# A change to a kernel

A Trainium2 kernel in raw Bass. Each change is traced through the code before it is run; then its result is given, and at the end why.

## The inputs

From the reference program:

~~~python
D_MODEL = 1024
BATCH = 1
SEQ = 2048
DEPTH = 1
DEC_BATCH = 8
DEC_SEQ = 8
PAST_LEN = 1024
PAGE_SIZE = 128
DILATED_GROUPS = ((128, 1), (512, 4), (2048, 16))
N_GROUPS = 3
HEADS_PER_GROUP = 4
HEAD_DIM_A = 64
N_HEADS_A = N_GROUPS * HEADS_PER_GROUP
WIDTH_A = N_HEADS_A * HEAD_DIM_A
STEPS_BACK = 128
A_BLOCK = 128
N_HEADS_B = 6
HEAD_DIM_B = 128
WIDTH_B = N_HEADS_B * HEAD_DIM_B
CONV_WIDTH = 4
CONV_DIM = 3 * WIDTH_B
GDN_CHUNK = 64
COL_QA = 0
COL_KA = COL_QA + WIDTH_A
COL_VA = COL_KA + WIDTH_A
COL_ZA = COL_VA + WIDTH_A
COL_QKVB = COL_ZA + WIDTH_A
COL_ZB = COL_QKVB + CONV_DIM
COL_AB = COL_ZB + WIDTH_B
COL_BB = COL_AB + N_HEADS_B
COL_GA = COL_BB + N_HEADS_B
COL_GB = COL_GA + D_MODEL
IN_WIDTH = COL_GB + D_MODEL
DEEPNORM_ALPHA = (2 * DEPTH) ** 0.25
DEEPNORM_BETA = (8 * DEPTH) ** -0.25
LN_EPS = 1e-5
RMS_EPS = 1e-6
kernel_name = 'dilated_swa_gated_deltanet_hybrid_step'
_drawn_inputs = setup_inputs
def setup_inputs(seed: int = 0) -> dict:
    key = jax.random.key(seed)
    ks = jax.random.split(key, 21)
    f32 = jnp.float32
    nrm = lambda k, shape, s: jax.random.normal(k, shape, f32) * s
    win_len = [min(w, PAST_LEN) for (w, _) in DILATED_GROUPS]
    win_shape = lambda L: (DEPTH, DEC_BATCH, L, 2, HEADS_PER_GROUP, HEAD_DIM_A)
    dt = jnp.exp(jax.random.uniform(ks[14], (DEPTH, N_HEADS_B), f32, np.log(1e-3), np.log(1e-1)))
    return {
        'x_prompt': nrm(ks[0], (BATCH, SEQ, D_MODEL), 1.0),
        'x_sample': nrm(ks[1], (DEC_BATCH, DEC_SEQ, D_MODEL), 1.0),
        'c_prompt': nrm(ks[2], (BATCH, D_MODEL), 1.0),
        'c_sample': nrm(ks[3], (DEC_BATCH, D_MODEL), 1.0),
        'cache_win1': nrm(ks[4], win_shape(win_len[0]), 1.0),
        'cache_win2': nrm(ks[5], win_shape(win_len[1]), 1.0),
        'cache_win3': nrm(ks[6], win_shape(win_len[2]), 1.0),
        'state_gdn': nrm(ks[7], (DEPTH, DEC_BATCH, N_HEADS_B, HEAD_DIM_B, HEAD_DIM_B), 0.2),
        'state_conv': nrm(ks[8], (DEPTH, DEC_BATCH, CONV_WIDTH - 1, CONV_DIM), 1.0),
        'w_ada': nrm(ks[9], (DEPTH, D_MODEL, 3 * D_MODEL), 0.5 * D_MODEL ** -0.5),
        'b_ada': nrm(ks[10], (DEPTH, 3 * D_MODEL), 0.01),
        'w_in': nrm(ks[11], (DEPTH, D_MODEL, IN_WIDTH), D_MODEL ** -0.5),
        'conv_w': nrm(ks[12], (DEPTH, CONV_WIDTH, CONV_DIM), CONV_WIDTH ** -0.5),
        'a_log': jnp.log(jax.random.uniform(ks[13], (DEPTH, N_HEADS_B), f32, 1.0, 16.0)),
        'dt_bias': dt + jnp.log(-jnp.expm1(-dt)),
        'gdn_norm': 1.0 + nrm(ks[15], (DEPTH, HEAD_DIM_B), 0.02),
        'w_out_a': nrm(ks[16], (DEPTH, WIDTH_A, D_MODEL), WIDTH_A ** -0.5),
        'w_out_b': nrm(ks[17], (DEPTH, WIDTH_B, D_MODEL), WIDTH_B ** -0.5),
        'w_o': nrm(ks[18], (DEPTH, D_MODEL, D_MODEL), DEEPNORM_BETA * D_MODEL ** -0.5),
        'ln_g': 1.0 + nrm(ks[19], (DEPTH, D_MODEL), 0.02),
        'ln_b': nrm(ks[20], (DEPTH, D_MODEL), 0.02),
    }
def setup_inputs(seed=0):
    import zlib
    import numpy as np
    out = dict(_drawn_inputs(seed))
    spreads = {}
    factors = {'cache_win1': 8.0,
     'cache_win2': 8.0,
     'cache_win3': 8.0,
     'gdn_norm': 8.0,
     'w_out_a': 4.192,
     'ln_g': 2.839,
     'ln_b': 2.949}
    for name, (base, spread) in spreads.items():
        noise = np.random.default_rng([zlib.crc32(name.encode()), seed]).standard_normal(out[name].shape)
        drawn = base * np.exp(spread * noise) if base else spread * noise
        out[name] = __import__('jax').numpy.asarray(drawn.astype(out[name].dtype))
    for name, factor in factors.items():
        out[name] = (out[name] * factor).astype(out[name].dtype)
    return out
~~~

## The kernel

This version passes the check below. Parts that the changes do not touch are left out, as marked.

~~~python
from contextlib import ExitStack
import numpy as np
import concourse.bass as bass
from concourse import mybir
F32 = mybir.dt.float32
F32R = mybir.dt.float32r
ALU = mybir.AluOpType
ACT = mybir.ActivationFunctionType
AX = mybir.AxisListType
P = 128
D = 1024
KT = D // P
SEQ = 2048
NSEQ, TS = 8, 8
SAMP = NSEQ * TS
# ... lines 16 to 18 left out
NG = len(GROUPS)
HPG, DH = 4, 64
GW = HPG * DH
WA = NG * GW
NHB, DB = 6, 128
# ... lines 24 to 32 left out
NBLK = SEQ // P
# ... lines 34 to 39 left out
EXT = TAPS - 1 + TS
# ... lines 41 to 54 left out
SS = SAMP // 2
HS = NSEQ // 2
# ... lines 57 to 69 left out
S_PRE, S_SAMP = TAPS - 1, TAPS - 1 + PT
S_W = S_SAMP + NSEQ * EXT
def modulate_and_project(nc, t, sc, ab, g_last, head):
    with ExitStack() as ctx:
        sb = lambda name, shape, dt=F32, where=ctx: where.enter_context(nc.sbuf_tensor(name, shape, dt))
        sem = t["sem"]
# ... lines 76 to 112 left out
        c_sb, b_ss, ident = sb("ada_c", [P, KT, NC]), sb("ada_b_ss", [P, 2 * KT]), sb("ada_ident", [P, P])
        mods = sb("ada_mods", [P, 2 * KT, NC])
        bank = [ctx.enter_context(nc.psum_tensor(f"ps_f{b}", [P, 512], F32)) for b in range(8)]
        SETS, D_BANK, N_BANK = (bank[0:3], bank[3:6]), bank[6], bank[7]
# ... lines 117 to 119 left out
        cleared, silu_done, ada_done, row_put, turned, mod_ready = (sem(n) for n in ("ada_cleared", "silu_done", "ada_done", "ada_row_put", "ada_turned", "mod_ready"))
        of = lambda name, keys: {k: sem(f"{name}_{k[0]}_{k[1]}") for k in keys}
        READ = [(s, m) for s in range(2) for m in ("11", "12", "21", "22")] + [(0, "21v")]
# ... lines 123 to 515 left out
        def _(dve):
# ... lines 517 to 521 left out
            def weigh(q, name):
                b11, b21, b12, b22 = sources(q)
                dve.wait_ge(raw_in[q % 2], 16 * (q // 2 + 1))
                if name == "T1":
                    dve.wait_ge(w_lo_done[0], q + 1)
                    put(dve.tensor_tensor(b11, b12, b11, ALU.subtract), T1)
                elif name == "T3":
                    dve.wait_ge(T1, q + 1)
                    put(dve.tensor_tensor(b12, b22, b12, ALU.subtract), T3)
                elif name == "T2":
                    dve.wait_ge(T1, q + 1)
                    if q:
                        dve.wait_ge(full[3], units(q - 1))
                    if q == NPAIR:
                        wait_value(dve, len(VB) - 1)
                    put(dve.tensor_tensor(w_sum[:, :], b22, b11, ALU.subtract), T2)
                else:
                    dve.wait_ge(w_lo_done[1], q + 1)
                    dve.wait_ge(T2, q + 1)
                    put(dve.tensor_tensor(b21, b21, w_sum[:, :], ALU.subtract), N4)
# ... lines 542 to 580 left out
            def add(q, u, h, j):
# ... lines 582 to 600 left out
                if m < n:
                    left, right = left[:, m:n], right[:, m:n]
                    if is_conv(q):
                        dst = x[:, S_SAMP:S_W].rearrange("p (s e) -> p s e", e=EXT)[:, HS * h:HS * (h + 1), S_PRE:]
                        left, right = (y.rearrange("p (s e) -> p s e", e=TS) for y in (left, right))
                    else:
                        dst = x[:, S_SAMP + SS * h:S_SAMP + SS * (h + 1)]
# ... lines 608 to 780 left out
        def _(pool):
# ... lines 782 to 787 left out
            def store(q):
                s, n = of_pass(q), SPAN[of_pass(q)]
                dst = t[dict(q="q_d", k="k_T", z="z_d", g="g_d")[kind(q)]]
# ... lines 791 to 835 left out
PAIR = 2 * DH
NP_ = HPG // 2
NPT = NG * NP_
MASKED = -1.0e30
HEAD = 4 * P
def first_pair(nc, t, scope):
    sb = lambda name, shape, where=scope: where.enter_context(nc.sbuf_tensor(name, shape, F32))
    pair = dict(causal_T=sb("causal_T", [P, P]), sub_w=sb("sub_w0", [NSUB, SUB // 2, SUB]))
    with ExitStack() as early:
        pair.update(tri=sb("tri_incl", [P, 2, P], early), same=sb("same", [P, 2, P], early), norm_rows=sb("norm_in", [NHB * NBLK, 2, P], early))
# ... lines 846 to 852 stand in the diff
def system_blocks(t, c, UA, s):
    rows = lambda a: slice(SUB * a, SUB * (a + 1))
# ... lines 855 to 860 left out
def eliminate(dve, u, w, prod, step, p, i):
    n, m, done = i // 2 + 1, PIVOTS - i, SUB_STEPS * p + steps_before(i)
    sets = [slice(s, n, 2) for s in range(min(n, 2))]
    for s, rows in enumerate(sets):
# ... lines 865 to 867 left out
        dve.tensor_tensor(prod[:, rows, 0:m], u[:, i:i + 1, i + 1:].broadcast_to(some), w[:, rows, i:i + 1].broadcast_to(some), ALU.mult).then_inc(step, 1)
# ... lines 869 to 871 left out
def head_places(nc, coef_shape):
# ... lines 873 to 877 left out
        head.update(bias=sb("bias_p", [P, NG, HPG, 2 * P]), ident=sb("ident_a", [P, P]))
    head.update(qk_in=nc.alloc_semaphore(name="head_qk_in"), v_in=nc.alloc_semaphore(name="head_v_in"),
# ... lines 880 to 887 left out
def sample_inputs(nc, t, scope, pair, first):
    sb = lambda where, name, shape: where.enter_context(nc.sbuf_tensor(name, shape, F32))
    with ExitStack() as early:
        pair.update(UA=sb(early, "UA_first", [P, 2, NHB, 2, P]), G_in=sb(early, "G_first", [P, 2, NHB, P]),
                    ET=sb(early, "ET_first", [P, 2, NHB, P]), xkq=sb(early, "xkq_first", [P, 4, NHB, 2, P]),
                    xv=sb(early, "xv_first", [P, 2, NHB, P]))
    late = dict(kc=sb(scope, "kc", [P, NSEQ, NP_, CACHED]), q_in=sb(scope, "q_s", [P, NPT, SAMP]),
                k_new=sb(scope, "k_new", [P, NPT, SAMP]), v_new=sb(scope, "v_new", [SAMP, NG, GW]),
                bias=sb(scope, "bias_s", [P, 2, KEYS]), ident=sb(scope, "ident_s", [P, P]),
                q_bd=sb(scope, "q_bd_s", [P, NPT, NSEQ, HPG, TS]))
    late.update(dt_b=sb(scope, "dt_b", [P, NHB]), a_log=sb(scope, "a_log", [P, NHB]))
    words = lambda x: int(np.prod(x.shape[1:]))
    sb(scope, "first_rest", [P, sum(words(first[name]) for name in ('q', 'k', 'v')) - sum(map(words, late.values()))])
    sem = t["sem"]
    late.update(k_in=[sem(f"kc_in{a}") for a in range(2)], small_in=sem("small_in_s"), put=sem("q_put_s"))
    return late
def attend_prompt(nc, t, first, late, pair, g_last):
    with ExitStack() as ctx:
        sb = lambda name, shape, dt=F32: ctx.enter_context(nc.sbuf_tensor(name, shape, dt))
        pb = lambda name, shape: ctx.enter_context(nc.psum_tensor(name, shape, F32))
        sem = t["sem"]
# ... lines 909 to 914 left out
        bias, ident = first["bias"], first["ident"]
# ... lines 916 to 918 left out
        probs_T = sb("probs_T", [P, NP_, 4, P])
# ... lines 920 to 923 left out
        ps_t = [pb(f"ps_t{p}", [P, 4, P]) for p in range(NP_)]
        ps_o = pb("ps_o", [P, NP_, P])
# ... lines 926 to 934 left out
        t_full = [sem(f"t_full{p}") for p in range(NP_)]
        t_read = [sem(f"t_read{p}") for p in range(NP_)]
        row_stored = [sem(f"row_stored{g}") for g in range(NG)]
        stats_stored = sem("stats_stored")
        late.update(rows_out=row_stored, stats_out=stats_stored)
# ... lines 940 to 1041 left out
        def _(pool):
# ... lines 1043 to 1046 left out
            for p in range(NP_):
                for h in range(2):
                    half = slice(DH * h, DH * (h + 1))
# ... lines 1050 to 1054 left out
        def _(pe):
            pe.wait_ge(first_in[0], 32)
            def score(x):
                for p in range(NP_):
                    if x.after(1):
                        pe.wait_ge(s_read[p], 2 * x.u)
                    for h in range(2):
                        half = slice(DH * h, DH * (h + 1))
# ... lines 1063 to 1076 left out
            def weigh(x):
                if x.after(1):
                    pe.wait_ge(o_read, x.u)
                for p in range(NP_):
                    pe.wait_ge(t_read[p], x.u + 1)
                    for b in range(x.kb):
                        for h in range(2):
                            v = v_sb[x.g][:, x.b - (x.kb - 1) + b, DH * (2 * p + h):DH * (2 * p + h + 1)]
                            last = pe.matmul(ps_o[DH * h:DH * (h + 1), p, :], v, probs_T[:, p, 2 * h + b, :],
                                             start=b == 0, stop=b == x.kb - 1, tile_position=(0, DH * h))
                last.then_inc(o_full, 1)
# ... lines 1088 to 1106 left out
        def turn(eng, copy, p, x):
# ... lines 1108 to 1110 left out
            src, dst = ps_t[p][:, :, :], probs_T[:, p, :, :]
            if x.kb == 1:
                src, dst = ps_t[p][:, 0:4:2, :], probs_T[:, p, 0:4:2, :]
            copy(dst, src).then_inc(t_read[p], 1)
        @block.vector
        def _(dve):
            dve.wait_ge(g_last, 32)
            dve.wait_ge(bias0_in, 16)
            def maxima(x):
                for p in range(NP_):
                    dve.wait_ge(s_full[p], x.u + 1)
                    if x.after(2):
                        dve.wait_ge(exp_done[p], 2 * (x.u - 1))
                    if x.after(1):
                        dve.wait_ge(stat_put, x.u)
                    dve.memset(turnstile[:, p:p + 1], 0.0)
                    for h in range(2):
                        head = 2 * p + h
                        off = 2 * P - P * x.kb
                        dve.tensor_tensor_reduce(out=scores[:, x.slot, p, h, 0:P * x.kb], in0=ps_s[p][h][:, 0:P * x.kb],
                                                 in1=bias[:, x.g, head, off:], scale=DH ** -0.5, scalar=-3.0e38, op0=ALU.add,
                                                 op1=ALU.max, accum_out=top[:, head:head + 1]).then_inc(s_read[p], 1)
                for p in range(NP_):
                    dve.wait_ge(s_read[p], 2 * (x.u + 1))
                dve.tensor_scalar(neg[:, x.slot, :], top[:, :], -1.0, None, ALU.mult).then_inc(neg_put, 1)
                dve.tensor_scalar(stats[:, x.g, x.b:x.b + 1, 0:HPG], top[:, :].unsqueeze(1), -1.0, None,
                                  ALU.mult).then_inc(stat_put, 1)
# ... lines 1138 to 1155 left out
        def _(act):
            def exps(x):
                act.wait_ge(neg_put, x.u + 1)
                for p in range(NP_):
                    if x.after(2):
                        act.wait_ge(t_full[p], x.u - 1)
                    for h in range(2):
                        head = 2 * p + h
                        act.activation(probs[:, x.slot, p, h, 0:P * x.kb], scores[:, x.slot, p, h, 0:P * x.kb], ACT.Exp,
                                       bias=neg[:, x.slot, head:head + 1],
                                       accum_out=stats[:, x.g, x.b:x.b + 1, HPG + head]).then_inc(exp_done[p], 1)
            def step(nxt, now, prev):
                if prev:
                    turn(act, lambda o, i: act.activation(o, i, ACT.Copy), 1, prev)
# ... lines 1170 to 1173 left out
KT_C = CACHED // P
HALF = NSEQ // 2
QR = HPG * TS
NEWC = NG * SAMP
BANKS = [P + NEWC, KEPT[1]] + [512] * (KEPT[2] // 512)
# ... lines 1179 to 1184 stand in the diff
        sb = lambda name, shape, dt=F32: ctx.enter_context(nc.sbuf_tensor(name, shape, dt))
        pb = lambda name, shape: ctx.enter_context(nc.psum_tensor(name, shape, F32))
        sem = t["sem"]
        kc, k_new, v_new, bias, ident, q_bd = (late[n] for n in ("kc", "k_new", "v_new", "bias", "ident", "q_bd"))
        k_in, small_in, q_put = late["k_in"], late["small_in"], late["put"]
        vc = sb("vc", [P, NSEQ, KT_C, GW])
        probs = sb("probs_s", [P, KEYS])
        probs_T = sb("probs_T_s", [P, KT_C, P])
        new_T = sb("new_T_s", [SAMP, NG, P])
# ... lines 1194 to 1197 left out
        att = sb("att_s", [P, NPT, SAMP])
        o_rows = sb("o_rows_s", [P, WA])
        dt_b, a_log, tri, same, rows = late["dt_b"], late["a_log"], pair["tri"], pair["same"], pair["norm_rows"]
# ... lines 1201 to 1204 left out
        UA, G_in, ET, xkq = (pair[n] for n in ("UA", "G_in", "ET", "xkq"))
        gram, masked, G_used, E_done, u_out = (pair[n] for n in ("gram", "masked", "G_used", "E_done", "u_out"))
        g_c = sb("g_c", [P, NBLK, NHB])
        ps_s = [pb(f"ps_ss{b}", [P, 512]) for b in range(len(BANKS))]
        ps_t = [pb(f"ps_st{b}", [P, 4, P]) for b in range(2)]
        ps_o = pb("ps_so", [P, 2 * 512])
        ps_g = pb("ps_G", [P, 512])
# ... lines 1212 to 1218 stand in the diff
        row_put, row_out = sem("g_row_put"), sem("g_row_out")
        W = NHB * NBLK
        AT_SS = 2 * NB * NHB
# ... lines 1222 to 1227 stand in the diff
        over = lambda s: s.unsqueeze(1).broadcast_to([P, NB, NHB])
        block = ctx.enter_context(nc.Block(name="attend_samples"))
        ROUNDS = [list(range(r, min(r + 4, KT_C))) for r in range(0, KT_C, 4)] + ["new"]
# ... lines 1231 to 1234 left out
        def _(sp):
# ... lines 1236 to 1240 left out
            sp.wait_ge(scored, 1)
            load_kq(0), load_kq(1)
            for c in range(2):
                sp.wait_ge(masked, 3 * c + 3)
                for dst, src in system_blocks(t, c, UA[:, c], 0):
                    sp.dma_start(dst, src).then_inc(u_out[0], 16)
            for s in range(2):
                sp.wait_ge(u_out[s], 64)
            sp.dma_start(pair["sub_u"][0:NSUB // 2], system_of(t, 0)).then_inc(pair["sub_in"][0], 16)
            sp.wait_ge(scored, 2)
# ... lines 1251 to 1262 stand in the diff
            pool.wait_ge(late["stats_out"], 16 * 6)
            for g in range(NG):
                pool.wait_ge(late["rows_out"][g], 16 * 4)
            for s in range(HALF):
# ... lines 1267 to 1276 stand in the diff
                pool.wait_ge(masked, 3 * c + 3)
                for dst, src in system_blocks(t, c, UA[:, c], 1):
                    pool.dma_start(dst, src).then_inc(u_out[1], 16)
            for s in range(2):
                pool.wait_ge(u_out[s], 64)
            pool.dma_start(pair["sub_u"][NSUB // 2:], system_of(t, 0)).then_inc(pair["sub_in"][1], 16)
        @block.tensor
        def _(pe):
            pe.wait_ge(q_put, 1 + 4 * NG)
            def score(a):
                pe.wait_ge(k_in[a], 16 * HALF)
# ... lines 1288 to 1301 left out
                last.then_inc(scored, 1)
            def turn(a):
                pe.wait_ge(softened, a + 1)
                if a:
                    pe.wait_ge(att_put, 4)
                for r, tiles in enumerate(ROUNDS):
                    u = len(ROUNDS) * a + r
                    if u >= 2:
# ... lines 1310 to 1315 stand in the diff
                    else:
# ... lines 1317 to 1323 stand in the diff
                    pe.wait_ge(o_put, 1)
                for g in range(NG):
                    cols = slice(GW * g, GW * (g + 1))
                    pe.matmul(ps_o[:, cols], new_T[:, g, :], v_new[:, g, :], start=True, stop=False)
                    for k in range(tile0[g], tile0[g + 1]):
# ... lines 1329 to 1336 stand in the diff
                for p in range(NP_):
                    for g in range(NG):
                        at = GW * g + PAIR * p
                        last = pe.transpose(ps_t[p][:, g, :], o_rows[:, at:at + PAIR], ident[:, :])
                last.then_inc(o_turned, 1)
            def turn_norms():
                pe.wait_ge(norm_in, 16 * NHB)
                for z in range(2):
                    last = pe.transpose(ss[:, z].rearrange("p f b -> p (f b)"), rows[:, z, :], ident[0:W, 0:W])
                last.then_inc(turned_norms, 1)
            def add_up():
                pe.wait_ge(loaded, 64)
                pe.wait_ge(v, 5)
                for n, m in enumerate((tri, same)):
                    pe.matmul(sums(n, *prompt).rearrange("p (b h) -> p b h", h=NHB), m[:, 0, :], c["g"][:, 0:NBLK], start=True, stop=True)
# ... lines 1352 to 1357 stand in the diff
                    if c:
                        pe.wait_ge(masked, u + 1)
                    else:
                        pe.wait_ge(maxed, 2)
                    for h in (2 * u, 2 * u + 1):
                        last = pe.matmul(ps_s[u][:, 256 * (h % 2):256 * (h % 2 + 1)], xkq[:, c, h, 0, :],
                                         xkq[:, c, h, :, :].rearrange("p a n -> p (a n)"), start=True, stop=True)
                    last.then_inc(gram, 1)
            score(0)
            add_up()
            turn_norms()
# ... lines 1369 to 1376 stand in the diff
            turn_back(1)
        @block.vector
        def _(dve):
            n = [0]
            def link(ins):
                n[0] += 1
                ins.then_inc(chain, 1)
                dve.wait_ge(chain, n[0])
            def maxima(a):
                dve.wait_ge(small_in, 80)
                dve.wait_ge(scored, a + 1)
                if a:
                    dve.wait_ge(t_full, len(ROUNDS))
                at = 0
                for b, w in enumerate(BANKS):
                    ins = dve.tensor_tensor_reduce(out=probs[:, at:at + w], in0=ps_s[b][:, 0:w], in1=bias[:, a, at:at + w],
                                                   scale=1.0, scalar=-3.0e38, op0=ALU.add, op1=ALU.max,
                                                   accum_out=top[:, b:b + 1])
                    at += w
                    if b < len(BANKS) - 1:
                        link(ins)
                ins.then_inc(maxed, 1)
                dve.wait_ge(maxed, a + 1)
                dve.tensor_reduce(neg[:, :], top[:, :], AX.X, ALU.max, negate=True).then_inc(neg_done, 1)
            def shares(a):
# ... lines 1402 to 1431 stand in the diff
                ins.then_inc(v, 1)
                dve.wait_ge(v, l[0])
            def polished(ins):
                m[0] += 1
                ins.then_inc(polish, 1)
# ... lines 1437 to 1443 left out
            def steps_of_g():
# ... lines 1445 to 1449 left out
                dve.tensor_copy(g_c[:, :, :], c["g"][:, 0:NBLK]).then_inc(g_flat, 1)
# ... lines 1451 to 1463 left out
            def sums_of_g():
# ... lines 1465 to 1467 left out
                for rows_, bl in (prompt, sample):
# ... lines 1469 to 1471 left out
                    if bl.start == 0:
                        dve.tensor_tensor(c["log_c_G"][:, bl], log_c[:, 0].rearrange("p h b -> p b h"), G, ALU.subtract)
# ... lines 1474 to 1476 left out
            def products():
                dve.wait_ge(a_done, 8)
# ... lines 1479 to 1488 stand in the diff
                    dve.wait_ge(gram, 3 * c + u + 1)
                    two = slice(2 * u, 2 * u + 2)
                    dve.tensor_tensor(UA[:, c, two], ps_s[u][:, :].rearrange("p (h a n) -> p h a n", h=2, a=2),
                                      ET[:, c, two].unsqueeze(2).broadcast_to([P, 2, 2, P]), ALU.mult).then_inc(masked, 1)
            def solve(piece):
                if piece == 0:
                    for s in range(2):
                        dve.wait_ge(pair["sub_in"][s], 16)
                    dve.wait_ge(pair["sub_ready"], 16)
                for i in range(4 * piece, 4 * piece + 4):
                    eliminate(dve, pair["sub_u"], pair["sub_w"], sub_prod, pair["sub_step"], 0, i)
# ... lines 1500 to 1502 left out
            maxima(0)
            rows_of_G()
# ... lines 1505 to 1520 stand in the diff
            def link(ins):
                n[0] += 1
                ins.then_inc(a_done, 1)
                act.wait_ge(a_done, n[0])
            def exps(a):
# ... lines 1526 to 1528 left out
                act.activation(probs[:, :], probs[:, :], ACT.Exp, bias=neg[:, :], accum_out=den[:, :]).then_inc(exped, 1)
# ... lines 1530 to 1539 left out
            act.activation(rn[:, :], rn[:, :], ACT.Exp, scale=-0.5).then_inc(rough, 1)
# ... lines 1541 to 1544 left out
            act.activation(log_c[:, 1], log_c[:, 0], ACT.Exp, scale=-1.0).then_inc(logged, 1)
            act.wait_ge(v, 11)
            link(act.activation(c["eG"][:, 0:NBLK], c["G"][:, 0:NBLK], ACT.Exp))
            link(act.activation(c["eG"][0:SAMP, NBLK:], c["G"][0:SAMP, NBLK:], ACT.Exp))
            two = coef[:, 0:NBLK, 3:5, :].rearrange("p b c h -> p b (c h)")
            link(act.activation(two, two, ACT.Exp))
            two = coef[0:SAMP, NBLK:, 3:5, :].rearrange("p b c h -> p b (c h)")
            link(act.activation(two, two, ACT.Exp))
# ... lines 1553 to 1563 stand in the diff
class Steps:
    def __init__(self, sem, names):
        self.sem, self.names, self.n = sem, names, 0
    def done(self, ins, name):
        assert self.names[self.n % len(self.names)] == name, (name, self.names[self.n % len(self.names)])
        self.n += 1
        ins.then_inc(self.sem, 1)
    def wait(self, eng, name, i=0):
        eng.wait_ge(self.sem, len(self.names) * i + self.names.index(name) + 1)
    def wait_back(self, eng, name, i):
        if not (isinstance(i, int) and i < 2):
            eng.wait_ge(self.sem, len(self.names) * i + self.names.index(name) + 1 - 2 * len(self.names))
    def wait_last(self, eng, name, i):
        if not (isinstance(i, int) and i == 0):
            eng.wait_ge(self.sem, len(self.names) * i + self.names.index(name) + 1 - len(self.names))
# ... lines 1579 to 1608 left out
    late.update(loaded=t["sem"]("e_loaded"), st_in=t["sem"]("e_state_in"), gate_in=t["sem"]("gate_in"))
# ... lines 1610 to 1640 left out
def delta_prompt(nc, t, coef, late, pair, sc, tail):
    NP2 = NBLK // 2
    with ExitStack() as ctx:
        sb = lambda name, shape, dt=F32: ctx.enter_context(nc.sbuf_tensor(name, shape, dt))
        sem = t["sem"]
# ... lines 1646 to 1648 left out
        ident, causal_T = pair["ident"], pair["causal_T"]
        xkq = [pair["xkq"][:, j] for j in range(4)] + many("xkq", 4, [P, NHB, 2, P])
        xv = [pair["xv"][:, j] for j in range(2)] + many("xv", 2, HW)
        G_in, ET = ([pair[n][:, j] for j in range(2)] for n in ("G_in", "ET"))
        UA = [pair["UA"][:, j] for j in range(2)] + many("UA", 4, [P, NHB, 2, P])
        k_dec, bv = many("k_dec", 4, HW), many("bv", 4, HW)
        TT = many("TT", 2, [P, 2, NHB, P])
# ... lines 1656 to 1658 left out
        S, S_dec, rv, vn, qs, o = sb("S", HW), sb("S_dec", HW), sb("rv", HW), sb("vn", HW), sb("qs", HW), many("o_d", 2, HW)
# ... lines 1660 to 1667 left out
        u_out, sub_in = pair["u_out"], [[pair["sub_in"][s], sem(f"sub_in{s}1")] for s in range(2)]
        sub_out, tt_in = sem("sub_out"), [[sem(f"tt_in{s}{j}") for j in range(2)] for s in range(2)]
        o_out, o_last, s_out = [sem(f"o_out{j}") for j in range(2)], sem("o_last"), sem("s_out")
        late.update(o_out=o_out, o_last=o_last, s_out=s_out)
        G_loaded, sub_ready = pair["G_loaded"], [pair["sub_ready"], sem("sub_ready1")]
        G_used = pair["G_used"]
# ... lines 1674 to 1678 left out
        rv_put, S_put, o_put, faded = sem("rv_put"), sem("S_put"), sem("o_put"), sem("S_faded")
        E_done, kd_put, bv_put, TT32, TT64 = pair["E_done"], sem("kd_put"), sem("bv_put"), sem("TT32"), sem("TT64")
# ... lines 1681 to 1690 left out
        def load_solution(q, p, s):
# ... lines 1692 to 1696 left out
            for a in range(P // SUB):
                dst = TT[p % 2].rearrange("p c h r -> p (c h) r")
# ... lines 1699 to 1796 left out
        def _(pool):
# ... lines 1798 to 1801 left out
            def gates(c):
                pool.wait_ge(G_loaded[c % 2], 16 * (c // 2))
                if c >= 2:
                    pool.wait_ge(masked, 3 * (c - 2) + 3)
                pool.tensor_tensor(ET[c % 2][:, :, :], G_in[c % 2][:, :, :], heads2(causal_T), ALU.add).then_inc(G_used, 1)
# ... lines 1807 to 1842 left out
        def _(pe):
            pe.wait_ge(pair["causal_in"], 32)
            def grams(c, parts=range(3)):
                x = xkq[c % 8]
                if 0 in parts:
                    pe.wait_ge(xkq_in[c % 8], 32 * (c // 8 + 1))
                for u in parts:
                    if c % 2 and u:
                        pe.wait_ge(masked, 3 * (c - 1) + u)
                    elif c >= 2:
                        pe.wait_ge(kd_put if bank_of(c, u) < 2 else bv_put, c - c % 2 - 1)
                    for h in (2 * u, 2 * u + 1):
                        last = pe.matmul(A[bank_of(c, u)][:, 256 * (h % 2):256 * (h % 2 + 1)], x[:, h, 0, :],
                                         x[:, h, :, :].rearrange("p a n -> p (a n)"), start=True, stop=True)
                    last.then_inc(gram, 1)
# ... lines 1858 to 1951 left out
            def outputs(c):
                for z in range(2):
                    pe.wait_ge(vn_put, 2 * c + z + 1)
                    for h in range(3 * z, 3 * z + 3):
                        last = pe.matmul(C[z][:, h % 3, :], k_dec[c % 4][:, h, :], vn[:, h, :], start=True, stop=True)
                    last.then_inc(kv, 1)
                for z in range(2):
                    pe.wait_ge(qs_put, 2 * c + z + 1)
                    for h in range(3 * z, 3 * z + 3):
                        last = pe.matmul(C[2 + z][:, h % 3, :], UA[c % 6][:, h, 1, :], vn[:, h, :], start=True, stop=True)
                    last.then_inc(Av, 1)
            def gates():
                pe.wait_ge(gate_in, 16 * 7)
                pe.wait_ge(kd_put, NBLK - 1)
                for z in range(2):
                    for k in range(KT + 1):
                        for s in range(4):
                            at = slice(P * s, P * (s + 1))
                            lhs, rhs = (sc[:, k, :], w_gate[k][:, 512 * z:512 * (z + 1)]) if k < KT else (late["ones"][0:1, 0:SUB], b_gate[z])
                            last = pe.matmul(A[z][SUB * s:SUB * (s + 1), 0:P], lhs, rhs[:, at], start=k == 0, stop=k == KT,
                                             tile_position=(0, SUB * s))
                last.then_inc(gate_full, 1)
# ... lines 1974 to 2023 left out
        def _(dve):
            def mask(c):
                dve.wait_ge(E_done, c + 1)
                if c >= 6:
                    dve.wait_ge(Av, 2 * (c - 6) + 2)
                    for s in range(2):
                        dve.wait_ge(u_out[s], 32 * (c - 5))
                for u in range(3):
                    dve.wait_ge(gram, 3 * c + u + 1)
                    two = slice(2 * u, 2 * u + 2)
                    dve.tensor_tensor(UA[c % 6][:, two, :, :], A[bank_of(c, u)].rearrange("p (h a n) -> p h a n", h=2, a=2),
                                      ET[c % 2][:, two, :].unsqueeze(2).broadcast_to([P, 2, 2, P]), ALU.mult).then_inc(masked, 1)
            def solve(p, piece):
                u, w = sub_u[p % 2], sub_w[p % 2]
                if piece == 0:
                    for s in range(2):
                        dve.wait_ge(sub_in[s][p % 2], 16 * (p // 2 + 1))
                    dve.wait_ge(sub_ready[p % 2], 16 * (p // 2 + 1))
                for i in range(4 * piece, min(4 * piece + 4, PIVOTS)):
                    eliminate(dve, u, w, sub_prod, sub_step, p, i)
# ... lines 2044 to 2051 left out
                    last = dve.transpose(T[c % 2][r, :, col:col + SUB], x[r, :, r])
                last.then_inc(Td, 1)
            def residual(c):
# ... lines 2055 to 2060 stand in the diff
                        last = dve.scalar_tensor_tensor(out=rv[:, h, :], in0=C[z][:, h % 3, :], scalar=cf("eG", c, h),
                                                        in1=bv[c % 4][:, h, :], op0=ALU.mult, op1=ALU.subtract)
# ... lines 2063 to 2069 left out
            def result(c):
                if c >= 2:
                    dve.wait_ge(o_out[c % 2], 16 * (c // 2))
                for z in range(2):
                    dve.wait_ge(Av, 2 * c + z + 1)
                    dve.tensor_tensor(o[c % 2][:, H3[z], :], C[2 + z][:, 0:3, :], qs[:, H3[z], :], ALU.add).then_inc(o_put, 1)
# ... lines 2076 to 2082 stand in the diff
                    state(c)
                if it == NP2 - 1:
                    first_differences(dve, tail, 1)
                if later(it + 1):
                    solve(it + 1, 5), solve(it + 1, 6), solve(it + 1, 7)
                if later(it + 2):
                    mask(a)
                if has(it):
                    result(c)
                if later(it + 2):
                    mask(a + 1)
# ... lines 2094 to 2111 left out
        def _(act):
# ... lines 2113 to 2159 left out
            def put64(c):
                act.wait_ge(YT64, c + 1)
                act.activation(TT[c // 2 % 2][0:64, c % 2, :, 64:], A[2 * (c % 2) + 1][0:64, 0:384].rearrange("p (h n) -> p h n", n=64),
                               ACT.Copy, scale=-1.0).then_inc(TT64, 1)
            def queries(c):
                for z in range(2):
                    act.wait_ge(qS, 2 * c + z + 1)
                    if c:
                        act.wait_ge(o_put, 2 * (c - 1) + z + 1)
                    for h in range(3 * z, 3 * z + 3):
                        last = act.activation(qs[:, h, :], C[2 + z][:, h % 3, :], ACT.Copy, scale=cf("eG", c, h))
                    last.then_inc(qs_put, 1)
            def fade(c):
                if c == 0:
                    act.wait_ge(zeroed, 2)
                for z in range(2):
                    if c:
                        act.wait_ge(S_put, 2 * (c - 1) + z + 1)
                    for h in range(3 * z, 3 * z + 3):
                        last = act.activation(S_dec[:, h, :], S[:, h, :], ACT.Copy, scale=cf("decay_S", c, h))
                    last.then_inc(faded, 1)
# ... lines 2181 to 2186 stand in the diff
            for it in ITS:
                a, b, c = 2 * (it + 2), 2 * (it + 1), 2 * it
# ... lines 2189 to 2239 left out
def heads2(x):
    return x[:, :].unsqueeze(1).broadcast_to([P, NHB, P])
def delta_samples(nc, t, coef, late, eps_o, tail, s_kept):
    with ExitStack() as ctx:
        sb = lambda name, shape, dt=F32: ctx.enter_context(nc.sbuf_tensor(name, shape, dt))
        pb = lambda name, shape: ctx.enter_context(nc.psum_tensor(name, shape, F32))
        sem = t["sem"]
        R = SAMP
        ident, ones, tri, limit, level0, level0_T, levels, of_seq, in_seq, x, st, loaded = (
            late[n] for n in ("ident", "ones", "tri", "limit", "level0", "level0_T", "levels", "of_seq", "in_seq", "x", "st", "loaded"))
        AT, T, TT = sb("AT_e", [R, NHB, R]), sb("T_e", [R, NHB, R]), sb("TT_e", [R, NHB, R])
# ... lines 2251 to 2266 left out
        bank = [pb(f"ps_e{b}", [P, 512]) for b in range(8)]
# ... lines 2268 to 2289 left out
        pair = lambda z, h: bank[z][R * (h % 2):R * (h % 2 + 1), P * (h // 2):P * (h // 2 + 1)]
# ... lines 2291 to 2451 left out
        def _(dve):
# ... lines 2453 to 2531 left out
            def gated_part(b, k):
# ... lines 2533 to 2535 left out
                for lo, hi in [(4 * k, 4 * k + 4)] if k != 1 else [(4, 6), (6, 8)]:
                    src = of_bank(b, k)[:, lo - 4 * k:hi - 4 * k, :]
                    if hi <= KA:
                        ins = tt(gated_of[b][:, lo:hi, :], src, rows2[:, b, lo:hi, :], ALU.mult)
# ... lines 2540 to 2603 left out
SUP = 256
NSUP = SEQ // SUP
KA = WA // P
FEW = T_ZA + T_ZB
RAW = 2
RING_M = 4
RING_G = 3
NF = D // P
LASTW = SUP + SAMP
# ... lines 2613 to 2616 left out
def first_blocks(nc, t, coef_shape):
    with ExitStack() as early:
# ... lines 2619 to 2621 left out
        first.update(ident=sb("ident_f", [P, P]))
        with ExitStack() as place:
            first["state"] = place.enter_context(nc.sbuf_tensor("state_new0", [P, NSEQ, P], F32))
        first.update(prod=sb("prod", [P, 2, LASTW]), merged=sb("merged", [P, 2, LASTW]),
                     stat=sb("stat_f", [P, 2, NG, NSTAT]), norm=sb("norm_f", [P, 1]))
# ... lines 2627 to 2629 left out
        with ExitStack() as rows:
            first["rows"] = rows.enter_context(nc.sbuf_tensor("rows_f", [P, 2, 2 * KA, P], F32))
        first.update(x=sb("x_res", [P, 2, D]), gate_p=sb("gate_p", [P, D]))
        first.update(z=sb("z_f", [P, FEW, P]), w_raw=sb("w_tail_first", [P, 2 * KA * P]))
# ... lines 2634 to 2642 left out
        first.update(gated=sb("gated_f", [P, FEW, P]), z_one=sb("z_one_f", [P, FEW, P]), gated_one=sb("gated_one_f", [P, FEW, P]))
    sem = t["sem"]
    cut = lambda at, n: [first["small"][:, j, at:at + n] for j in range(2)]
    first.update(least=cut(0, HPG), total=cut(HPG, HPG))
# ... lines 2647 to 2650 left out
    first.update(const_in=sem("tail_in"), w_first_in=sem("tail_w_in"), w_hi_put=sem("tail_w_hi"),
                 row_in=[sem(f"tail_rows{b}") for b in range(2)], z_in=[sem(f"tail_z{b}") for b in range(2)],
                 dve=[Steps(sem(f"tail_dve{b}"), ["least", "diff", "wd", "total", "rtotal", "share", "ss", "eps", "rs", "o", "att", "g0", "g1", "g2"]) for b in range(2)],
                 act=[Steps(sem(f"tail_act{b}"), three + ["root", "hi"]) for b, three in enumerate((["share", "squares", "spread"], ["share", "spread", "squares"]))],
                 pe=[Steps(sem(f"tail_pe{b}"), ["turn0", "turn1", "turn2"]) for b in range(2)])
    first["words"] = -(-int(np.prod(coef_shape[1:])) // 8) * 8 + P + SUB * SUB + SUB // 2 * SUB + (4 * KA + FEW + 2 * KA) * P
    return first
def merge_and_finish(nc, t, eps_o, first, s_kept):
    with ExitStack() as ctx:
# ... lines 2660 to 2662 left out
        sem = t["sem"]
        sb("first_blocks", [P, first["words"]])
        ident, norm, prod, merged, rows2, stat2 = (first[n] for n in ("ident", "norm", "prod", "merged", "rows", "stat"))
# ... lines 2666 to 2670 left out
        gates = sb("gates", [P, RING_G, 2, LASTW])
# ... lines 2672 to 2688 left out
        ps_m = [ctx.enter_context(nc.psum_tensor(f"ps_fm{b}", [P, 512], F32)) for b in range(RING_M)]
        with ExitStack() as early:
            ps_t = [early.enter_context(nc.psum_tensor(f"ps_ft{b}", [P, 4, P], F32)) for b in range(3)]
        ps_o = [ctx.enter_context(nc.psum_tensor(f"ps_out{j}", [P, 2, 512], F32)) for j in range(2)]
# ... lines 2693 to 2713 left out
        LAST = NSUP - 1
# ... lines 2715 to 3114 left out
    tiles = lambda m: m.reshape(KT, P, -1, P).transpose(2, 1, 0, 3).reshape(-1, P, KT * P)
# ... lines 3116 to 3133 left out
    bias = np.full((P, NG, HPG, 2 * P), MASKED, f)
# ... lines 3135 to 3143 left out
        new = tok[:, None] - tok[None, :]
# ... lines 3145 to 3154 left out
    pair = lambda b: ((i // (2 * b) == j // (2 * b)) & (i // b % 2 == 1) & (j // b % 2 == 0)).astype(f)
    low = lambda m, b: m.reshape(P, -1, 2, b)[:, :, 0, :].reshape(P, P // 2)
    tri = (i <= j).astype(f)
# ... lines 3158 to 3177 left out
        def sem(name):
            taken.append(nc.alloc_semaphore(name=name))
            return taken[-1]
# ... lines 3181 to 3198 left out
            coef = inner.enter_context(nc.sbuf_tensor("coef", [P, NBLK + 1, len(COEF), NHB], F32))
# ... lines 3200 to 3203 left out
                pair["ident"] = early.enter_context(nc.sbuf_tensor("ident_top", [P, P], F32))
# ... lines 3205 to 3253 left out
~~~

## The check

Each version is built for the chip and then run in the instruction-level simulator with its race detector on. The run must end, and the outputs must be finite and agree with the reference within bounds. A version can fail by a data race, a semaphore race, a deadlock, NaN or inf, wrong values, a read of memory that it has not written, or a refusal by the build. The simulator fills memory that was never written with NaN and refuses most reads of bytes that still belong to an earlier tile.

## Change 1, to the kernel above

~~~diff
--- before.py
+++ after.py
@@ -846,7 +846,7 @@
     pair["sub_u"] = sb("sub_u0", [NSUB, SUB, SUB])
     sem = t["sem"]
     pair.update(xkq_in=[sem(f"xkq_in{j}") for j in range(4)], xv_in=[sem(f"xv_in{j}") for j in range(2)], loaded=sem("g_loaded"),
-                norm_in=sem("g_norm_in"), u_out=[sem(f"u_out{s}") for s in range(2)], sub_in=[sem(f"sub_in{s}0") for s in range(2)], G_first_in=sem("G_first_in"),
+                norm_in=sem("g_norm_in"), u_out=[sem(f"u_out{s}") for s in range(2)], sub_in=[sem(f"sub_in{s}0") for s in range(2)], att_out=sem("att_out"),
                 G_loaded=[sem(f"G_loaded{j}") for j in range(2)], sub_ready=sem("sub_ready0"), G_used=sem("G_used"), gram=sem("gram"),
                 masked=sem("UA_done"), sub_step=sem("sub_step"), E_done=sem("E_done"), causal_in=sem("causal_in"))
     return pair
@@ -1179,6 +1179,7 @@
 KEYS = sum(BANKS)
 COEF = ("beta", "neg_beta_eG", "eG", "decay_k", "decay_S", "G", "g", "c", "decay_kc", "norm_k", "log_c_G")
 LEAST_C = 1.0e-30
+BEFORE = 6
 def attend_samples(nc, t, late, ab, coef, eps_o, pair):
     NB = NBLK + 1
     with ExitStack() as ctx:
@@ -1212,7 +1213,7 @@
         v_in = [sem(f"vc_in{a}") for a in range(2)]
         scored, attended, maxed, softened = sem("scored"), sem("attended"), sem("maxed"), sem("softened")
         chain, neg_done, o_put, o_turned = sem("chain_s"), sem("neg_done_s"), sem("o_put_s"), sem("o_turned_s")
-        exped, t_full, t_read, att_put, att_out = sem("exped"), sem("t_full_s"), sem("t_read_s"), sem("att_put"), sem("att_out")
+        exped, t_full, t_read, att_put = sem("exped"), sem("t_full_s"), sem("t_read_s"), sem("att_put")
         loaded, v, a_done, summed = pair["loaded"], sem("g_dve"), sem("g_act"), sem("g_summed")
         rough, polish, cleared, logged = sem("g_rough"), sem("g_polish"), sem("g_cleared"), sem("g_logged")
         norm_in, turned_norms, g_flat = pair["norm_in"], sem("g_turned"), sem("g_flat")
@@ -1222,6 +1223,7 @@
         ss = ps_g[:, AT_SS:AT_SS + 2 * W].rearrange("p (z f b) -> p z f b", z=2, b=NBLK)
         sums = lambda n, rows_, bl: ps_g[rows_, NB * NHB * n + NHB * bl.start:NB * NHB * n + NHB * bl.stop]
         flat_G = ps_t[1][0:W, 0, :]
+        place_of_G = lambda c, h: ps_t[h // 4][:, h % 4, :] if c else ps_o[:, P * h:P * (h + 1)]
         prompt, sample = (slice(0, P), slice(0, NBLK)), (slice(0, SAMP), slice(NBLK, NB))
         c = {n: coef[:, :, k, :] for k, n in enumerate(COEF)}
         whole = {n: c[n][:, 0:NBLK].rearrange("p b h -> p h b") for n in COEF}
@@ -1251,12 +1253,11 @@
             load_kq(2), load_kq(3)
             for c in range(2):
                 sp.dma_start(pair["xv"][:, c], features[:, 2 * NHB:3 * NHB, P * c:P * (c + 1)]).then_inc(pair["xv_in"][c], 16)
-            sp.wait_ge(G_used, 2)
+            sp.wait_ge(row_out, 16)
             for c in range(2, 4):
                 sp.dma_start(G_in[:, c % 2].rearrange("p h n -> p (h n)"), t["G_rows"][c].partition_broadcast(P)).then_inc(pair["G_loaded"][c % 2], 16)
             sp.wait_ge(att_put, 8)
-            sp.dma_start(t["att_s"], att[:, :, :]).then_inc(att_out, 16)
-            sp.wait_ge(att_out, 16)
+            sp.dma_start(t["att_s"], att[:, :, :]).then_inc(pair["att_out"], 16)
         @block.gpsimd
         def _(pool):
             pool.memset(coef[:, :, :, :], 0.0).then_inc(cleared, 1)
@@ -1267,10 +1268,6 @@
                 pool.dma_start(vc[:, s], t["v_cache"][s]).then_inc(v_in[0], 16)
             pool.wait_ge(row_put, 1)
             pool.dma_start(t["G_rows"].rearrange("b (h p) -> (b h) p", p=P), G_row[:, :]).then_inc(row_out, 16)
-            pool.wait_ge(row_out, 16)
-            pool.wait_ge(scored, 1)
-            for c in range(2):
-                pool.dma_start(G_in[:, c].rearrange("p h n -> p (h n)"), t["G_rows"][c].partition_broadcast(P)).then_inc(pair["G_first_in"], 16)
             for s in range(HALF, NSEQ):
                 pool.dma_start(vc[:, s], t["v_cache"][s]).then_inc(v_in[1], 16)
             for c in range(2):
@@ -1310,6 +1307,8 @@
                         pe.wait_ge(t_read, u - 1)
                     elif u == 1:
                         pe.wait_ge(row_put, 1)
+                    if u == 2:
+                        decay_sums(0)
                     if tiles == "new":
                         for g in range(NG):
                             last = pe.transpose(ps_t[u % 2][0:SAMP, g, :], probs[:, P + SAMP * g:P + SAMP * (g + 1)], ident[:, :])
@@ -1317,7 +1316,7 @@
                         for n, k in enumerate(tiles):
                             last = pe.transpose(ps_t[u % 2][:, n, :], probs[:, col[k]:col[k] + P], ident[:, :])
                     last.then_inc(t_full, 1)
-            def weigh(a, after_two=lambda: None):
+            def weigh(a):
                 pe.wait_ge(v_in[a], 16 * HALF)
                 pe.wait_ge(t_read, len(ROUNDS) * (a + 1))
                 if a:
@@ -1329,8 +1328,6 @@
                         for s in range(HALF):
                             last = pe.matmul(ps_o[strip(s), cols], probs_T[:, k, strip(s)], vc[:, HALF * a + s, k, :],
                                              start=False, stop=k == tile0[g + 1] - 1, tile_position=(0, QR * s))
-                    if g == 1:
-                        after_two()
                 last.then_inc(attended, 1)
             def turn_back(a):
                 pe.wait_ge(o_put, a + 1)
@@ -1352,6 +1349,15 @@
                     pe.matmul(sums(n, *sample).unsqueeze(1), m[0:SAMP, 1, 0:SAMP], c["g"][0:SAMP, NBLK:], start=True, stop=True)
                 pe.wait_ge(g_flat, 1)
                 pe.matmul(flat_G, g_c[:, :, :].rearrange("p b h -> p (b h)"), tri[:, 0, :], start=True, stop=True).then_inc(summed, 1)
+            def decay_sums(c):
+                if c == 0:
+                    pe.wait_ge(pair["causal_in"], 32)
+                for h in range(NHB):
+                    if c and h == 4:
+                        pe.wait_ge(t_read, len(ROUNDS))
+                    pe.matmul(place_of_G(c, h), g_c[:, c, h:h + 1].broadcast_to([P, P]), tri[:, 0, :], start=True, stop=False)
+                    last = pe.matmul(place_of_G(c, h), ident[:, :], pair["causal_T"][:, :], start=False, stop=True)
+                last.then_inc(G_used, 1)
             def grams(c):
                 pe.wait_ge(pair["xkq_in"][c], 32)
                 for u in range(3):
@@ -1369,8 +1375,11 @@
             pe.wait_ge(maxed, 1)
             score(1)
             turn(0)
-            grams(0)
-            weigh(0, lambda: grams(1))
+            pe.wait_ge(t_read, len(ROUNDS) - 1)
+            decay_sums(1)
+            grams(0), grams(1)
+            pe.wait_ge(E_done, 2)
+            weigh(0)
             turn_back(0)
             turn(1)
             weigh(1)
@@ -1402,30 +1411,15 @@
                 dve.wait_ge(exped, a + 1)
                 link(dve.reciprocal(rden[:, :], den[:, :]))
                 dve.tensor_scalar(probs[:, :], probs[:, :], rden[:, :], None, ALU.mult).then_inc(softened, 1)
-            def turned(a):
+            def turned():
                 for r, tiles in enumerate(ROUNDS):
-                    dve.wait_ge(t_full, len(ROUNDS) * a + r + 1)
-                    if a and r == 0:
-                        dve.wait_ge(attended, 1)
-                    src = ps_t[(len(ROUNDS) * a + r) % 2]
+                    dve.wait_ge(t_full, r + 1)
+                    src = ps_t[r % 2]
                     if tiles == "new":
                         ins = dve.tensor_copy(new_T[:, :, :], src[0:SAMP, 0:NG, :])
                     else:
                         ins = dve.tensor_copy(probs_T[:, tiles[0]:tiles[-1] + 1, :], src[:, 0:len(tiles), :])
                     ins.then_inc(t_read, 1)
-            def outputs(a):
-                dve.wait_ge(attended, a + 1)
-                if a:
-                    dve.wait_ge(o_turned, 1)
-                dve.tensor_copy(o_rows[:, 0:2 * GW], ps_o[:, 0:2 * GW])
-                dve.tensor_copy(o_rows[:, 2 * GW:], ps_o[:, 2 * GW:NG * GW]).then_inc(o_put, 1)
-                dve.wait_ge(o_turned, a + 1)
-                for p in range(NP_):
-                    for h in range(2):
-                        half = slice(DH * h, DH * (h + 1))
-                        dst = att[half, :, SAMP // 2 * a:SAMP // 2 * (a + 1)].rearrange("p (g q) (s e) -> p g q s e", q=NP_, e=TS)
-                        src = ps_t[p][half, 0:NG, :].rearrange("p g (s h e) -> p g s h e", s=HALF, e=TS)
-                        dve.tensor_copy(dst[:, :, p], src[:, :, :, 2 * p + h, :]).then_inc(att_put, 1)
             m, l = [0], [0]
             def decay(ins):
                 l[0] += 1
@@ -1479,10 +1473,6 @@
                 dve.tensor_tensor(c["decay_kc"], c["decay_k"], c["c"], ALU.mult).then_inc(v, 1)
                 dve.scalar_tensor_tensor(out=c["neg_beta_eG"], in0=c["eG"], scalar=-1.0, in1=c["beta"],
                                          op0=ALU.mult, op1=ALU.mult).then_inc(v, 1)
-            def gates(c):
-                dve.wait_ge(pair["causal_in"], 32)
-                dve.wait_ge(pair["G_first_in"], 32)
-                dve.tensor_tensor(ET[:, c], G_in[:, c], heads2(pair["causal_T"]), ALU.add).then_inc(G_used, 1)
             def mask(c):
                 dve.wait_ge(E_done, c + 1)
                 for u in range(3):
@@ -1505,16 +1495,14 @@
             norms()
             shares(0)
             sums_of_g()
-            turned(0)
-            gates(0), gates(1)
-            maxima(1), shares(1)
-            mask(0), mask(1)
-            outputs(0)
-            turned(1)
+            turned()
+            maxima(1)
+            mask(0)
+            shares(1)
+            mask(1)
             products()
-            solve(0), solve(1), solve(2)
-            outputs(1)
-            solve(3), solve(4)
+            for piece in range(BEFORE):
+                solve(piece)
         @block.scalar
         def _(act):
             n = [0]
@@ -1553,11 +1541,35 @@
             def decays(c):
                 act.wait_ge(G_used, c + 1)
                 for h in range(NHB):
-                    last = act.activation(ET[:, c, h, :], ET[:, c, h, :], ACT.Exp, bias=coef[:, c, COEF.index("log_c_G"), h:h + 1])
+                    last = act.activation(ET[:, c, h, :], place_of_G(c, h), ACT.Exp, bias=coef[:, c, COEF.index("log_c_G"), h:h + 1])
                 last.then_inc(E_done, 1)
+            def turned():
+                for r, tiles in enumerate(ROUNDS):
+                    u = len(ROUNDS) + r
+                    act.wait_ge(t_full, u + 1)
+                    src = ps_t[u % 2]
+                    if tiles == "new":
+                        ins = act.activation(new_T[:, :, :], src[0:SAMP, 0:NG, :], ACT.Copy)
+                    else:
+                        ins = act.activation(probs_T[:, tiles[0]:tiles[-1] + 1, :], src[:, 0:len(tiles), :], ACT.Copy)
+                    ins.then_inc(t_read, 1)
+            def outputs(a):
+                act.wait_ge(attended, a + 1)
+                act.activation(o_rows[:, 0:2 * GW], ps_o[:, 0:2 * GW], ACT.Copy)
+                act.activation(o_rows[:, 2 * GW:], ps_o[:, 2 * GW:NG * GW], ACT.Copy).then_inc(o_put, 1)
+                act.wait_ge(o_turned, a + 1)
+                for p in range(NP_):
+                    for h in range(2):
+                        half = slice(DH * h, DH * (h + 1))
+                        dst = att[half, :, SAMP // 2 * a:SAMP // 2 * (a + 1)].rearrange("p (g q) (s e) -> p g q s e", q=NP_, e=TS)
+                        src = ps_t[p][half, 0:NG, :].rearrange("p g (s h e) -> p g s h e", s=HALF, e=TS)
+                        act.activation(dst[:, :, p], src[:, :, :, 2 * p + h, :], ACT.Copy).then_inc(att_put, 1)
             decays(0)
             exps(1)
             decays(1)
+            outputs(0)
+            turned()
+            outputs(1)
 NCO = len(COEF)
 LEVELS = [2 ** n for n in range(1, 7)]
 BIG = 1.0e30
@@ -2055,6 +2067,8 @@
                 for z in range(2):
                     dve.wait_ge(kS, 2 * c + z + 1)
                     dve.wait_ge(bv_put, c + 1)
+                    if c == 0:
+                        dve.wait_ge(pair["att_out"], 16)
                     if c:
                         dve.wait_ge(Tr, 2 * (c - 1) + z + 1)
                     for h in range(3 * z, 3 * z + 3):
@@ -2076,7 +2090,8 @@
             for it in ITS:
                 a, b, c = 2 * (it + 2), 2 * (it + 1), 2 * it
                 if it == -1:
-                    solve(0, 5), solve(0, 6), solve(0, 7)
+                    for piece in range(BEFORE, 8):
+                        solve(0, piece)
                 if later(it + 1):
                     solve(it + 1, 3), solve(it + 1, 4)
                 if has(it):
@@ -2181,6 +2196,8 @@
             def new_values(c):
                 for z in range(2):
                     act.wait_ge(Tr, 2 * c + z + 1)
+                    if c == 0:
+                        act.wait_ge(pair["att_out"], 16)
                     if c:
                         act.wait_ge(Av, 2 * (c - 1) + z + 1)
                     act.activation(vn[:, H3[z], :], C[z][:, 0:3, :], ACT.Copy, scale=-1.0).then_inc(vn_put, 1)
~~~

### Trace

**Step 1. Inventory.**
- `first_pair`: `G_first_in` goes; `att_out` becomes a semaphore held in `pair`.
- `attend_samples` setup: `BEFORE = 6`; local `att_out` goes; `place_of_G` names `ps_o` (c=0) or `ps_t` (c=1).
- SP: waits `row_out` instead of `G_used`; no final wait on `att_out`.
- Pool: three waits/loads for `G_in` chunks 0 and 1 are gone.
- PE: `decay_sums(0)` at u==2; `decay_sums(1)`, both `grams` and an `E_done` wait before `weigh(0)`; the `after_two` hook goes.
- DVE: `turned(1)`, `outputs` and `gates` go; new order; solve pieces 0 to 5.
- ACT: `decays` reads PSUM; gains `turned` and `outputs`.
- `delta_prompt`: `att_out` waits in `residual(0)` and `new_values(0)`; solve resumes at `BEFORE`.

**Step 2. Sizes.** `ps_s` has `len(BANKS)` tensors and `grams` uses three. Three banks, two `ps_t`, two for `ps_o` and one `ps_g` make 8. `BANKS` is then [320, 512, 512], `KT_C` is 9, and `ROUNDS` is [0-3], [4-7], [8], "new": length 4.

**Step 3. Value of the new sum.** The stationary operand is `g_c[:, c, h:h+1].broadcast_to([P, P])`, so out[m, n] is the sum over k of g[k]·tri[k, n], which is the prefix sum for `tri = (i <= j)`. `flat_G` uses the same product. The second matmul, `ident` against `causal_T`, adds the mask. Zero times -1e30 stays zero, so no NaN. This is the old `G_in + causal_T`, assuming `G_row` is a plain copy of `flat_G`; that copy is left out.

**Step 4. Accumulation bits.** c=0 puts h=0..3 in columns 0..511 of `ps_o` and h=4,5 in the next bank. Each h finishes its start/stop pair before the next `start=True`. The Trainium skill's PSUM page says `first_mm` clears bits in the bank and leaves data, so finished heads survive.

**Step 5. Operands of `decay_sums`.** `g_flat` ≥ 1 and `loaded` ≥ 64 were waited for in `add_up`; `causal_in` ≥ 32 is waited for inside. `ident` is already used by the preceding transposes. All are in SBUF, fp32, output 128 columns: legal.

**Step 6. Does c=1 overwrite unread probabilities?** `t_read` ≥ 3 precedes h=0..3 in `ps_t[0]`, which served rounds 0 and 2. `t_read` ≥ 4 precedes h=4 in `ps_t[1]`, which served rounds 1 and 3. `flat_G` in `ps_t[1]` was released by `row_put` at u=1. The places are free and no DVE read of those banks remains.

**Step 7. Reads by ACT.** `decays(c)` waits `G_used` ≥ c+1, raised on the last matmul. PE next writes `ps_o` in `weigh(0)`, after `pe.wait_ge(E_done, 2)`; that also frees `ps_t` for `turn_back(0)`. Between them only `ps_s` is written. No collision.

**Step 8. The bias lost its DVE ordering?** Formerly `G_used` came from DVE after `sums_of_g`. Now it comes from PE. `bias` reads `log_c_G`, written in the first (prompt) trip of `sums_of_g`. ACT passed `act.wait_ge(v, 11)` before its `eG` activation on the sample part of `c["G"]`, which DVE writes in the second trip. The `log_c_G` write is older than that on DVE, so the threshold covers it.

**Step 9. ET over kc.** The `early` stack closes before `kc` is allocated, so they overlap. UA covers words 0..3071, G_in to 4607, ET to 6143, `xkq` to 12287, `xv` to 13823; half 0 of `kc` is 0..9215. ET is now written by ACT without a `scored` wait, but `G_used` follows `score(0)` and `score(1)` on PE, whose matmuls complete in order. `G_in` is filled after SP's `scored` ≥ 2. UA writes follow `maxima(1)`'s `scored` wait. Ordered.

**Step 10. G loads.** Pool writes `G_rows` with `row_out`; SP waits 16 before reading, which also covers the lifetime of `G_row` that Pool's removed wait protected. Chunks 0 and 1 of `G_in` have no reader left, and chunks 2 and 3 still raise `G_loaded` to 16, as `gates(2)` and `gates(3)` expect.

**Step 11. Cycle?** DVE: `turned` (t_full 1..4), `maxima(1)`, `mask(0)`, `shares(1)`, `mask(1)`. PE: `decay_sums(1)` needs only `t_read` 4; `grams(0)` needs `maxed` 2 and xkq loads that SP issues after `scored` 1. `mask(0)` needs `E_done` 1 from ACT's `decays(0)`, before `exps(1)`. `shares(1)` needs `exped` 2, which needs `neg_done` 2. `grams(1)` needs `masked` 1, 2, 3. `decays(1)` needs `G_used` 2. Nothing points back.

**Step 12. Second half on ACT.** `outputs(0)` waits `attended` 1, raises `o_put` 1, waits `o_turned` 1, then `att_put` 4. PE `turn(1)` waits `softened` 2 and `att_put` 4; u=4..7 wait `t_read` 3..6. `t_read` 5 comes only after `t_full` 5, itself after PE saw 4, so DVE and ACT increments cannot mix. The dropped `attended` and `o_turned` waits of a=1 are covered by ACT having passed both in `outputs(0)`. `weigh(1)` waits `t_read` 8, then `o_put` 1; `turn_back(1)` waits `o_put` 2. `probs` is rewritten by `maxima(1)` only after `t_full` 4.

**Step 13. Copy shapes.** Source [64, 3, 4, 8] and destination [64, 3, 4, 8], same partition half, PSUM to SBUF on ACT: legal.

**Step 14. `grams` against DVE.** `ps_s[u]` is rewritten after `maxed` 2, then after `masked` u+1. Separate banks otherwise.

**Step 15. solve.** Pieces 0..5 are i=0..23 and pieces 6, 7 follow with p=0. Each pivot runs once, in the old order; `sub_in` waits stay in piece 0.

**Step 16. `att` still being stored?** SP no longer waits, so the block may end with the store reading `att` (384 words). `delta_prompt` reuses that memory. DVE waits 16 before its first `rv` write and ACT before its first `vn` write; both are 768 words and adjacent. Whether `att` lies wholly within them depends on allocations left out, among them those at lines 1194 to 1197, 1603 to 1608, 1646 to 1648, 1656 to 1658 and 3200 onward. The printed lines show no other claimant. Readers of `att_s` are also left out.

**Step 17. Weighing.** Every new PSUM place has a release wait, counts match, and no cycle appears. The riskiest access is the in-flight read of `att`, closed by the two `pair["att_out"]` waits if `rv` and `vn` are the tensors over it. The forecast is a pass, with a data race there as the main remaining risk.

Verdict before the run: it passes the check (chance of passing: 80 in 100).

### Result

The version passed the check. It also gave the right result on a Trainium2 chip.

## Why change 1 passed

A near version failed with a data race:

~~~text
PsumBankConflict: PSUM bank conflict (core 0): PE WRITE(ps_so) and the earlier Activation READ(ps_so) both use PSUM bank 6, partitions 0-31, and nothing orders them: the earlier instruction is Activation instruction #1238 and engine PE is only synchronized with Activation instructions through #1228.
Prior Instruction I-21268 : ACT Activation out=[dt.float32@ET_first_set+640:[[1536, 128], [1, 128]]] in=[dt.float32@ps_so_set+640:[[1024, 128], [1, 128]], dt.float32@coef_set+65:[[1122, 128], [1, 1]], 1, 0] func=ActivationFunctionType.Exp  update:S[E_done]++1
[cut]
~~~

From that version to this one:

~~~diff
--- before.py
+++ after.py
@@ -1224,5 +1224,5 @@
         sums = lambda n, rows_, bl: ps_g[rows_, NB * NHB * n + NHB * bl.start:NB * NHB * n + NHB * bl.stop]
         flat_G = ps_t[1][0:W, 0, :]
-        place_of_G = lambda c, h: ps_t[0][:, h - 2, :] if c and h >= 2 else ps_o[:, P * (NHB * c + h):P * (NHB * c + h + 1)]
+        place_of_G = lambda c, h: ps_t[h // 4][:, h % 4, :] if c else ps_o[:, P * h:P * (h + 1)]
         prompt, sample = (slice(0, P), slice(0, NBLK)), (slice(0, SAMP), slice(NBLK, NB))
         c = {n: coef[:, :, k, :] for k, n in enumerate(COEF)}
@@ -1354,4 +1354,6 @@
                     pe.wait_ge(pair["causal_in"], 32)
                 for h in range(NHB):
+                    if c and h == 4:
+                        pe.wait_ge(t_read, len(ROUNDS))
                     pe.matmul(place_of_G(c, h), g_c[:, c, h:h + 1].broadcast_to([P, P]), tri[:, 0, :], start=True, stop=False)
                     last = pe.matmul(place_of_G(c, h), ident[:, :], pair["causal_T"][:, :], start=False, stop=True)
~~~

The riskiest place is the PSUM that `decay_sums` lends to ACT. In this version `decay_sums(0)` fills `ps_o` and `decay_sums(1)` fills `ps_t[0]` for four heads and `ps_t[1]` for two. PE returns to `ps_o` only in `weigh(0)`, after `pe.wait_ge(E_done, 2)`. The transposed probabilities leave `ps_t` under `t_read` 3, and 4 before `h == 4`.

The near version's `place_of_G` put c=1, h=0 and 1 at `ps_o` columns 768 to 1023. Chunk 0's heads 4 and 5 are at 512 to 767, so both chunks shared the second `ps_o` bank. The message's ACT read at `ps_so_set+640` is chunk 0, h=5; `coef_set+65` agrees (10·6+5). It raises `E_done`, which PE first awaits after `decay_sums(1)`, so nothing ordered that read before the write. Different columns do not help. The message reports a conflict per bank and partitions, and the Trainium skill's PSUM page says two engines collide on one bank and 32-partition quadrant even at disjoint columns. That rule decides the case.

Moving chunk 1 wholly to `ps_t` removes the pair. The added `pe.wait_ge(t_read, len(ROUNDS))` serves the new use of `ps_t[1]`; a version with the move but without that wait was not run.

The trace in hindsight. Steps 6 and 7 decided it: chunk 1 goes to released `ps_t`, and `ps_o` is reused only after `E_done` 2. One slip: step 7, "Between them only `ps_s` is written", is false when counted from `decay_sums(0)`, since rounds 2 and 3 and `decay_sums(1)` write `ps_t` before `weigh(0)`; it holds only from `decay_sums(1)`. Step 2 rests on the left-out `KEPT` and `CACHED`, step 3 on the unseen copy into `G_row`, step 8 on unseen counts of `v`, and step 16 on unseen placement. The pass settles step 16's doubt about `att` for this build, as far as the race detector sees, and the chip gave the right result.

To carry over. When a change lends PSUM to another engine as scratch, list the banks and 32-partition quadrants of each chunk, and check that the writer's next access to any of those banks in the same quadrants, at any columns, comes after a wait on the reader's completion.
